# A change to a kernel

A Trainium2 kernel in raw Bass. Each change is traced through the code before it is run; then its result is given, and at the end why.

## The inputs

From the reference program:

~~~python
D_MODEL = 2048
BATCH = 1
SEQ = 256
DEPTH = 1
DEC_BATCH = 8
DEC_SEQ = 4
PAST_LEN = 256
PAGE_SIZE = 128
HEAD_DIM = 128
N_HEADS_TOTAL = D_MODEL // HEAD_DIM
N_HEADS_B = N_HEADS_TOTAL // 2
N_GROUPS_A = N_HEADS_TOTAL - N_HEADS_B
W_B = N_HEADS_B * HEAD_DIM
W_A = N_GROUPS_A * HEAD_DIM
D_MIX = W_A + W_B
CHUNK = 128
MOBA_BLOCK = 256
MOBA_TOPK = 3
MOBA_GATHER_ROWS = 64
NUM_BUCKETS = 32
MAX_DISTANCE = 1024
CONV_W = 3
D_FF = ((8 * D_MODEL // 3 + 127) // 128) * 128
ALPHA = (2 * DEPTH) ** 0.25
BETA = (8 * DEPTH) ** -0.25
LN_EPS = 1e-5
NEG_INF = -1e30
kernel_name = 'hymba_gmlp_moba_convffn_decoder_step'
_drawn_inputs = setup_inputs
def setup_inputs(seed: int = 0) -> dict:
    key = jax.random.key(seed)
    ks = jax.random.split(key, 32)
    f32 = jnp.float32
    n_pages = PAST_LEN // PAGE_SIZE
    n_used = DEC_BATCH * n_pages
    n_phys = n_used + max(1, n_used // 4)
    def nrm(k, shape, s):
        return jax.random.normal(k, shape, f32) * s
    page_table = jax.random.permutation(ks[0], n_phys)[:n_used].reshape(DEC_BATCH, n_pages).astype(jnp.int32)
    return {
        'x_prompt': nrm(ks[1], (BATCH, SEQ, D_MODEL), 1.0),
        'x_sample': nrm(ks[2], (DEC_BATCH, DEC_SEQ, D_MODEL), 1.0),
        'cache_k': nrm(ks[3], (DEPTH, n_phys, PAGE_SIZE, N_HEADS_B, HEAD_DIM), 1.0),
        'cache_v': nrm(ks[4], (DEPTH, n_phys, PAGE_SIZE, N_HEADS_B, HEAD_DIM), 1.0),
        'state_ffn_conv': nrm(ks[5], (DEPTH, DEC_BATCH, CONV_W - 1, 2 * D_FF), 1.0),
        'page_table': page_table,
        'c_prompt': nrm(ks[6], (BATCH, D_MODEL), 1.0),
        'c_sample': nrm(ks[7], (DEC_BATCH, D_MODEL), 1.0),
        'w_ada': nrm(ks[8], (DEPTH, D_MODEL, 6 * D_MODEL), 0.5 * D_MODEL ** -0.5),
        'b_ada': nrm(ks[9], (DEPTH, 6 * D_MODEL), 0.02),
        'w_in': nrm(ks[10], (DEPTH, D_MODEL, 3 * W_B + 2 * W_A), D_MODEL ** -0.5),
        'ln_sgu_g': 1.0 + nrm(ks[11], (DEPTH, W_A), 0.1),
        'ln_sgu_b': nrm(ks[12], (DEPTH, W_A), 0.02),
        'w_s': nrm(ks[13], (DEPTH, N_GROUPS_A, CHUNK, CHUNK), CHUNK ** -0.5),
        'b_s': 1.0 + nrm(ks[14], (DEPTH, N_GROUPS_A, CHUNK), 0.1),
        'rel_bias': nrm(ks[15], (NUM_BUCKETS, N_HEADS_B), 0.5),
        'norm_a_g': 1.0 + nrm(ks[16], (DEPTH, W_A), 0.1),
        'norm_b_g': 1.0 + nrm(ks[17], (DEPTH, W_B), 0.1),
        'w_out': nrm(ks[18], (DEPTH, D_MIX, D_MODEL), BETA * D_MIX ** -0.5),
        'ln1_g': 1.0 + nrm(ks[19], (DEPTH, D_MODEL), 0.1),
        'ln1_b': nrm(ks[20], (DEPTH, D_MODEL), 0.02),
        'w_up': nrm(ks[21], (DEPTH, D_MODEL, 2 * D_FF), D_MODEL ** -0.5),
        'w_conv': nrm(ks[22], (DEPTH, CONV_W, 2 * D_FF), CONV_W ** -0.5),
        'b_conv': nrm(ks[23], (DEPTH, 2 * D_FF), 0.02),
        'w_down': nrm(ks[24], (DEPTH, D_FF, D_MODEL), BETA * D_FF ** -0.5),
        'ln2_g': 1.0 + nrm(ks[25], (DEPTH, D_MODEL), 0.1),
        'ln2_b': nrm(ks[26], (DEPTH, D_MODEL), 0.02),
    }
def setup_inputs(seed=0):
    import zlib
    import numpy as np
    out = dict(_drawn_inputs(seed))
    spreads = {}
    factors = {'ln_sgu_b': 2.905,
     'b_s': 6.115,
     'norm_a_g': 5.522,
     'norm_b_g': 5.584,
     'ln1_b': 2.878,
     'b_conv': 8.0,
     'ln2_b': 2.907}
    for name, (base, spread) in spreads.items():
        noise = np.random.default_rng([zlib.crc32(name.encode()), seed]).standard_normal(out[name].shape)
        drawn = base * np.exp(spread * noise) if base else spread * noise
        out[name] = __import__('jax').numpy.asarray(drawn.astype(out[name].dtype))
    for name, factor in factors.items():
        out[name] = (out[name] * factor).astype(out[name].dtype)
    return out
~~~

## The kernel

This version passes the check below. Parts that the changes do not touch are left out, as marked.

~~~python
import math
from contextlib import ExitStack
import concourse.bass as bass
import numpy as np
from concourse import mybir
F32 = mybir.dt.float32
F32R = mybir.dt.float32r
I32 = mybir.dt.int32
ALU = mybir.AluOpType
ACT = mybir.ActivationFunctionType
AX = mybir.AxisListType
P = 128
D = 2048
SEQ = 256
NSEQ, TOK = 8, 4
SAMP = NSEQ * TOK
ROWS = SEQ + SAMP
HEADS = 8
# ... lines 19 to 21 left out
KT = D // P
FT = FF // P
BUCKETS, MAXDIST = 32, 1024
# ... lines 25 to 31 left out
OUT_BANKS = (2, 3, 6, 7)
MODS = 9
# ... lines 34 to 57 stand in the diff
C_ALL = 608
REL_MAX = PAST + TOK - 1
REL_N = REL_MAX + 1 + 127
def buckets(n):
    nf = np.maximum(n, 1).astype(np.float32)
    half = BUCKETS // 2
# ... lines 64 to 78 left out
    hot = np.zeros((BUCKETS + 1, REL_N), np.float32)
# ... lines 80 to 84 left out
        self.eng, self.sem, self.n, self.it, self.per, self.start = eng, sem, 0, None, 0, 0
    def link(self, ins):
        self.n += 1
        ins.then_inc(self.sem, 1)
        self.eng.wait_ge(self.sem, self.n if self.it is None else self.it * self.per + self.n)
    def enter(self, it, per):
        self.it, self.per, self.start = it, per, self.n
    def leave(self, iterations):
        assert self.n - self.start == self.per, (self.n - self.start, self.per)
        self.n += self.per * (iterations - 1)
        self.it = None
def decoder_layer_program(nc, io, n_phys):
    with ExitStack() as ctx:
# ... lines 98 to 100 left out
        def place(name, shape, dt=F32, over=None):
            nonlocal top
            size = (4 * int(np.prod(shape[1:])) + 31) // 32 * 32
            offset = top if over is None else over
            if over is None:
                top += size
            assert offset + size <= SBUF_BYTES - 32, (name, offset + size)
            return nc.alloc_sbuf_tensor_at(name, shape, dt, offset=base + offset), offset
        T = KT * ROWS
        xT, _ = place("xT", [P, T])
        hH, o_h = place("hH", [P, T], F32R)
        hL, _ = place("hL", [P, T], F32R)
        modT, _ = place("modT", [P, 96 * MODS])
        vec, _ = place("vec", [P, V_ALL])
        cst, _ = place("cst", [P, C_ALL])
        ones, _ = place("ones", [P, P])
        cT, _ = place("cT", [P, KT * 32])
        raw, _ = place("raw", [P, RING * SLAB])
        wH, _ = place("wH", [P, RING * SLAB], F32R)
        wL, _ = place("wL", [P, RING * SLAB], F32R)
        ada, _ = place("ada", [P, RING * 1024])
        adaS, _ = place("adaS", [P, 512])
# ... lines 123 to 125 left out
        small, _ = place("small", [P, 160])
        cw, _ = place("cw", [P, 16])
        pages, _ = place("pages", [1, 16], I32)
        S4, o_s4 = place("S4", [P, 4 * ROWS])
        RN, _ = place("RN", [P, 2 * ROWS], over=o_s4)
        region = top
        proj, o_proj = place("proj", [P, 40 * ROWS])
        o_va = o_proj + 4 * 32 * ROWS
        Vrm, o_v = place("Vrm", [P, 2 * 1024])
# ... lines 135 to 140 stand in the diff
        bvec, _ = place("bvec", [HEADS, 2 * REL_N], over=o_vn + 1632)
        RR, _ = place("RR", [P, 2 * ROWS], over=o_vas)
        VA, _ = place("VA", [P, 2 * 1024], over=o_va)
        Tm, _ = place("Tm", [P, 2 * 512], over=o_s4)
        Lp, _ = place("Lp", [P, 2 * 384], over=o_va)
        Pp, _ = place("Pp", [P, 2 * 384], over=o_va + 3072)
        PTp, _ = place("PTp", [P, 2 * 384], over=o_va + 6144)
        TB, _ = place("TB", [P, HEADS * 256], over=o_h)
        BS, _ = place("BS", [P, 1024], over=o_h + 8192)
        Ls, _ = place("Ls", [P, 2 * ROWS], over=o_h + 8192)
        SBi, _ = place("SBi", [P, 2 * ROWS], over=o_h + 12288)
        E4, _ = place("E4", [P, 2 * TOK], over=o_h + 14592)
        Qm, _ = place("Qm", [P, 2 * 256], over=o_h + 14624)
        PTs, _ = place("PTs", [P, 4 * P], over=o_h + 16672)
        PN, _ = place("PN", [SAMP, 2 * P], over=o_h + 18720)
        KV, _ = place("KV", [P, 2 * 2048], over=o_h + 20480)
        SG, _ = place("SG", [P, 1024], over=o_s4)
        SH, _ = place("SH", [P, 1024], over=o_past)
        PTm, _ = place("PTm", [P, 2 * 512], over=o_ws)
        OS, _ = place("OS", [P, 2 * P], over=o_bd)
        top = region
        ffH, _ = place("ffH", [P, 16 * ROWS], F32R)
        ffL, _ = place("ffL", [P, 16 * ROWS], F32R)
        U, _ = place("U", [P, 4 * UW])
        CV, o_cv = place("CV", [P, 4 * CW])
        SA, o_sa = place("SA", [P, 2 * CW])
        Ff, _ = place("Ff", [P, 2 * ROWS])
        E, _ = place("E", [P, 2 * FT * 18])
        DG, _ = place("DG", [P, 6 * P], over=o_cv)
        H2, _ = place("H2", [P, 4 * ROWS], over=o_sa)
        ps = ctx.enter_context(nc.psum_tensor("ps", [P, 8, 512], F32))
        bias_rows = nc.dram_tensor("bias_rows", [2 * HEADS, REL_N], F32, kind="Internal").ap()
        ident = cst[:, C_ID:C_ID + P]
        def sem(name):
# ... lines 175 to 180 stand in the diff
        tile_done = sem("tile_done")
        ada_used = sem("ada_used")
# ... lines 183 to 191 stand in the diff
        bvec_stored = sem("bvec_stored")
        sgu_in, table_in = sem("sgu_in"), sem("table_in")
        var_ready, va_sd, va_ready, gm_ready = sem("var_ready"), sem("va_sd"), sem("va_ready"), sem("gm_ready")
        logit_ready, exp_ready, prob_ready = sem("logit_ready"), sem("exp_ready"), sem("prob_ready")
        kv_in, kv_used = [sem("kv_in0"), sem("kv_in1")], sem("kv_used")
        qm_ready, ptm_ready, pages_in, tails_stored = sem("qm_ready"), sem("ptm_ready"), sem("pages_in"), sem("tails_stored")
        s_logit, s_exp, s_prob = sem("s_logit"), sem("s_exp"), sem("s_prob")
# ... lines 199 to 209 left out
        taken, done = [1] * 5 + [0] * 3, [0] * 8
        JOBS = {}
        def take(pe, job, bank, it=0, per=0):
            if taken[bank]:
                pe.wait_ge(bank_free[bank], taken[bank] + it * per)
            JOBS[job] = (bank, done[bank], taken[bank], per)
            taken[bank] += 1
            return ps[:, bank, :]
        def fill(ins, job):
            done[JOBS[job][0]] += 1
            ins.then_inc(bank_full[JOBS[job][0]], 1)
        def filled(eng, job, it=0):
            bank, n, _, per = JOBS[job]
            eng.wait_ge(bank_full[bank], n + 1 + it * per)
            return ps[:, bank, :]
        def release(ins, job):
            ins.then_inc(bank_free[JOBS[job][0]], 1)
        def released(eng, job, it=0):
            bank, _, n, per = JOBS[job]
            eng.wait_ge(bank_free[bank], n + 1 + it * per)
        def tile(t, k, lo=0, hi=ROWS):
            return t[:, k * ROWS + lo:k * ROWS + hi]
        def tiles(t, k, n, lo=0, hi=ROWS):
            if isinstance(k, int):
                v = t[:, k * ROWS:(k + n) * ROWS]
            else:
                v = t[:, bass.ds(k * ROWS, n * ROWS)]
            return v.rearrange("p (k c) -> p k c", k=n)[:, :, lo:hi]
        def spread(ap, *dims):
            return bass.AP(ap.tensor, ap.offset, [list(ap.ap[0])] + [list(d) for d in dims])
        def mods(k, n):
            if isinstance(k, int):
                v = modT[:, k * MODS:(k + n) * MODS]
            else:
                v = modT[:, bass.ds(k * MODS, n * MODS)]
            return (spread(v, [MODS, n], [0, SEQ]),
                    spread(v.rearrange("p (k c) -> p k c", k=n)[:, :, 1:MODS], [MODS, n], [1, NSEQ], [0, TOK]))
        def by_seq(v, n):
            return v.rearrange("p k (n t) -> p k n t", t=TOK)
# ... lines 249 to 256 left out
        def _(pe):
            def products(s, i, rhs_hi, rhs_lo, banks, first, last, ktiles=2, taking=None):
                pe.wait_ge(split_done, s + 1)
                n = len(banks)
                for t in range(n):
                    for kk in range(ktiles):
                        w = (i % RING) * SLAB + (kk * n + t) * P
                        start, stop = first and kk == 0, last and kk == ktiles - 1
                        if start:
                            taking(t)
                        out = ps[:, banks[t], 0:ROWS]
                        nc.tensor.matmul(out, wH[:, w:w + P], rhs_lo(kk), start=start, stop=False)
                        nc.tensor.matmul(out, wL[:, w:w + P], rhs_hi(kk), start=False, stop=False)
                        mm = nc.tensor.matmul(out, wH[:, w:w + P], rhs_hi(kk), start=False, stop=stop)
                        if kk == ktiles - 1 and t == n - 1:
# ... lines 272 to 279 stand in the diff
                    o = slot * 1024 + 256 * c
# ... lines 281 to 333 stand in the diff
                    job, n = ("v", r, hg), P if r < 2 else SAMP
                    b = take(pe, job, 3 * hg + r)
                    for h in range(4):
                        mm = nc.tensor.transpose(b[0:n, h * P:(h + 1) * P], tile(proj, 16 + 4 * hg + h, r * P, r * P + n), ident)
# ... lines 338 to 359 left out
            for g in range(HEADS):
                mm = nc.tensor.matmul(b[:, g * SAMP:(g + 1) * SAMP], VAs[0:SAMP, g * P:(g + 1) * P],
# ... lines 362 to 368 stand in the diff
                mm = nc.tensor.matmul(b[32 * hq:32 * hq + 32, hh * SAMP:(hh + 1) * SAMP], tile(proj, h, SEQ, ROWS),
                                      tile(proj, 8 + h, SEQ, ROWS), start=True, stop=True)
# ... lines 371 to 377 left out
                fill(nc.tensor.matmul(b[:, P:3 * P], q(P, 2 * P), k(0, 2 * P), start=True, stop=True), ("S", h))
# ... lines 379 to 449 left out
            for h in range(HEADS):
                hh, hq = divmod(h, 4)
                mm = nc.tensor.matmul(ps[32 * hq:32 * hq + 32, hh, 0:P], PN[0:SAMP, hh * P + 32 * hq:hh * P + 32 * hq + 32],
                                      Vn[0:SAMP, h * P:(h + 1) * P], start=False, stop=True)
# ... lines 454 to 460 stand in the diff
            b = take(pe, "OT", 5)
# ... lines 462 to 493 left out
            def up_group(s, i0, job, it, per, halves=2, units=None):
                banks = [0, 1, 2, 3] if halves == 2 else [0, 2]
                for j in range(8):
                    pe.wait_ge(h2_ready, j // 2 + 1)
                    products(s + j, i0 + j, lambda kk: tile(hH, 2 * j + kk), lambda kk: tile(hL, 2 * j + kk),
# ... lines 499 to 505 stand in the diff
            for ph in range(3):
                if ph == 0:
# ... lines 508 to 514 stand in the diff
                    with pe.Fori(0, 4) as g:
                        up_group(g * 8 + S_UP[0] + 32, 0, ("up", 0, "c"), g, 1)
# ... lines 517 to 543 left out
        def _(sp):
            def load(s, source, index, slot, cols=SLAB):
                if not isinstance(s, int) or s >= RING:
                    sp.wait_ge(split_done, s - RING + 1)
# ... lines 548 to 577 stand in the diff
                if s < S_OUT + 12:
                    load_ada(A_GATE + 20 + s - S_OUT, s % RING)
# ... lines 580 to 607 left out
        def _(act):
            def eps_col(i):
                return small[:, 140 + i:141 + i]
            def hi(s, n4, slot, cols=SLAB):
                act.wait_ge(raw_in[slot], n4 * 16 + 16)
                if not isinstance(s, int) or s >= RING:
                    act.wait_ge(used, s - RING + 1)
                o = slot * SLAB
                nc.scalar.activation(wH[:, o:o + cols], raw[:, o:o + cols], ACT.Copy).then_inc(hi_done, 1)
# ... lines 617 to 651 stand in the diff
                nc.scalar.activation(v, v, ACT.Gelu_apprx_tanh).then_inc(gelu_ready, 1)
# ... lines 653 to 657 left out
            nc.scalar.activation(small[:, 42:45], spread(small[:, 37:38], [2, 3]), ACT.Sqrt, bias=eps_col(0)).then_inc(va_sd, 1)
            act.wait_ge(gm_ready, 1)
            act.wait_ge(kv_stored, 16)
            nc.scalar.activation(tiles(proj, 16, 8), tiles(proj, 24, 8), ACT.Square).then_inc(sq_ready, 1)
            def root(a):
                job = ("sum a", "sum b")[a]
                b = filled(act, job)
                release(nc.scalar.activation(RR[:, a * ROWS:(a + 1) * ROWS], b[:, 0:ROWS], ACT.Sqrt, scale=1.0 / 1024, bias=eps_col(0)), job)
# ... lines 666 to 672 stand in the diff
                    act.wait_ge(logit_ready, h + 1)
# ... lines 674 to 693 left out
            for hh in range(2):
                e = nc.scalar.activation(Ls[:, hh * ROWS:(hh + 1) * ROWS], Ls[:, hh * ROWS:(hh + 1) * ROWS], ACT.Exp,
                                         bias=small[:, 58 + hh:59 + hh], accum_out=small[:, 60 + hh:61 + hh])
# ... lines 697 to 699 left out
            b = filled(act, "s PT")
            release(nc.scalar.activation(PTs[:, :], b, ACT.Copy), "s PT")
# ... lines 702 to 708 stand in the diff
            nc.scalar.activation(tiles(proj, 8, 8), tiles(proj, 0, 8), ACT.Square).then_inc(sq_ready, 1)
# ... lines 710 to 771 left out
            def up_silu(G, gg, halves=2):
# ... lines 773 to 776 left out
                nc.scalar.activation(tiles(ffH, gg * 2, halves), tiles(Ff, 0, halves), ACT.Copy).then_inc(ffH_ready, 1)
            for ph in range(3):
                s0, td, G0 = S_UP[ph], TD_UP[ph], GROUPS_BEFORE[ph]
                if ph == 0:
                    with act.Fori(0, 2) as u:
# ... lines 782 to 788 stand in the diff
                            if i % 8 == 0:
# ... lines 790 to 828 left out
        def _(dve):
            steps = Steps(dve, dve_step)
            vec_tt, vec_ts, vec_stt = nc.vector.tensor_tensor, nc.vector.tensor_scalar, nc.vector.scalar_tensor_tensor
            def lo(s, slot, cols=SLAB):
# ... lines 833 to 848 stand in the diff
                    for base_tile in bases:
# ... lines 850 to 865 stand in the diff
            nc.vector.memset(ones[:, :], 1.0)
            nc.vector.memset(small[:, :], 1.0)
            steps.link(nc.vector.memset(cw[:, :], 0.0))
            nc.vector.memset(small[:, 140:141], EPS)
# ... lines 870 to 916 stand in the diff
            vec_tt(w, w, spread(cst[:, C_TRI:C_TRI + P], [0, HEADS], [1, P]), ALU.mult)
            w = bd[:, :].rearrange("p (g t) -> p g t", g=HEADS)
# ... lines 919 to 964 left out
            def own_queries(n):
# ... lines 966 to 968 left out
                vec_tt(q, tiles(proj, 0, 8, SEQ, ROWS), spread(cst[:, C_M32 + n * SAMP:C_M32 + n * SAMP + 1], [0, HEADS], [1, SAMP]),
                       ALU.mult).then_inc(qm_ready, 1)
            own_queries(0)
            own_queries(1)
            steps.link(vec_tt(sbn, sbn, spread(cst[:, C_MN:C_MN + 1], [0, 2], [TOK, NSEQ], [1, TOK]), ALU.add))
# ... lines 974 to 980 stand in the diff
                return spread(vec[:, at:at + KT], [1, KT], [0, MODS])
# ... lines 982 to 1070 left out
                    out_step(2 + n)
            for hh in range(2):
# ... lines 1073 to 1079 stand in the diff
            out_step(13)
            invert_root(1)
# ... lines 1082 to 1252 left out
                centre(b4, 1)
        @block.gpsimd
# ... lines 1255 to 1269 stand in the diff
                pool.dma_start(at[:, :], bass.AP(io[name].tensor, 0, [[0, P], [1, 1024]])).then_inc(sgu_in, 16)
            load_rows(SG, "sgu_g")
# ... lines 1272 to 1344 left out
def kernel(**inputs):
# ... lines 1346 to 1348 left out
    f = np.ascontiguousarray
    def rows_t(p, s):
# ... lines 1351 to 1358 stand in the diff
    tile_of = lambda k: slice(k * P, (k + 1) * P)
    def slab(w, ks, ns):
# ... lines 1361 to 1366 left out
    down = [(2 * j, g) for g in range(4) for j in range(8)] + [(16 + 2 * j, g) for g in range(4) for j in range(8)] + \
           [(32 + 2 * j, g) for g in range(4) for j in range(5)]
# ... lines 1369 to 1380 stand in the diff
    taps = np.concatenate([a["w_conv"][0], a["b_conv"]], 0).reshape(4, 2 * FT, P).transpose(2, 1, 0).reshape(P, -1)
    vec = np.concatenate([col(a["b_ada"]), col(a["ln1_g"]), col(a["ln1_b"]), col(a["norm_a_g"]), col(a["norm_b_g"]),
# ... lines 1383 to 1387 left out
    cst, hot = shape_constants()
# ... lines 1389 to 1405 left out
    io = {k: nc.dram_tensor(k, v.shape, mybir.dt.from_np(v.dtype), kind="ExternalInput").ap() for k, v in arrays.items()}
# ... lines 1407 to 1417 left out
    half = HEADS * P
# ... lines 1419 to 1422 left out
~~~

## The check

Each version is built for the chip and then run in the instruction-level simulator with its race detector on. The run must end, and the outputs must be finite and agree with the reference within bounds. A version can fail by a data race, a semaphore race, a deadlock, NaN or inf, wrong values, a read of memory that it has not written, or a refusal by the build. The simulator fills memory that was never written with NaN and refuses most reads of bytes that still belong to an earlier tile. The race detector takes semaphore waits and drains, with what follows from them, as order. Queue order serves between TensorE's matmuls and transposes, except in the row-tile case below; on another engine it does not order a compute instruction's write after an earlier compute instruction's read, whatever the distance. It also counts as data races, when nothing orders them, two engines on one PSUM bank and 32-partition quadrant, reads included; two matmuls from different row tiles of one tiling mode into one bank and quadrant; and two Pool instructions in which different Q7 cores both read or both write the same 16 partitions, the cores being counted from each operand's start partition. A wait on an engine's compute instruction covers its earlier compute instructions. Most reads of SBUF or PSUM bytes last written under another tensor's name are refused, padding included.

## Change 1, to the kernel above

~~~diff
--- before.py
+++ after.py
@@ -34,24 +34,34 @@
 SLAB = 2 * 4 * P
 RING = 4
 AHEAD = 3
-IN_GROUPS, IN_STEPS = 10, 20
+IN_GROUPS = 10
+CHUNKS = [(0, 2), (2, 4), (6, 4), (10, 6)]
+IN_SLABS = [(c, g, half) for c, (_, nk) in enumerate(CHUNKS) for g in range(IN_GROUPS) for half in range(nk // 2)]
+IN_N = len(IN_SLABS)
 UP_GROUPS = [8, 8, 5]
 S_IN = 0
-S_OUT = S_IN + 4 * IN_STEPS
+S_OUT = S_IN + IN_N
 S_UP = [S_OUT + 32, S_OUT + 128, S_OUT + 224]
 S_DN = [S_UP[0] + 64, S_UP[1] + 64, S_UP[2] + 48]
 def slab_columns(s):
     tail = S_UP[2] + 40 <= s < S_DN[2] or (s >= S_DN[2] and (s - S_DN[2]) % 6 == 5)
     return SLAB // 2 if tail else SLAB
-TD_IN, TD_OUT = 0, 3 * 40
+TD_OUT = 3 * 40
 TD_UP = [3 * 48, 3 * 60, 3 * 72]
 TD_DN = [3 * 56, 3 * 68, 3 * 77 + 1]
 GROUPS_BEFORE = [0, 8, 16]
 ADA_STEPS = 16
-ADA_PAIRS = [(1, 6), (2, 7), (3, 8)]
-ADA_SINGLES = [9, 4, 5, 10, 11]
-A_IN, A_LAST, A_GATE, A_UP = 16, 112, 128, 160
+A_GATE, A_UP = 128, 160
 G1, SH2, SC2, G2 = 32, 48, 64, 80
+HALF = 8
+MOD_UNITS = [(0, HALF, 0, 16), (8, 16, 2, 18), (24, 16, 6, 22), (40, 16, SH2, SH2 + 4), (56, 16, 10, 26), (72, HALF, 14, 30),
+             (80, 16, SH2 + 8, SH2 + 12), (96, 16, SC2, SC2 + 4), (112, 16, SC2 + 8, SC2 + 12)]
+Q_GATE, Q_UP = 9, 11
+PARTS = {0: (0,), 1: (1, 2), 2: (3, 4), 4: (5, 6), 5: (7,)}
+def ada_through(i):
+    return HALF if i < 0 else HALF + 2 * min(i + 1, 8) if i < 10 else min(24 + (i - 9) * 8 // 5, A_GATE)
+UNIT_END = {q: min(i for i in range(-1, IN_N) if ada_through(i) >= a + n) for q, (a, n, _, _) in enumerate(MOD_UNITS)}
+TURN_AT = {UNIT_END[q] + (q > 1): q for q in range(len(MOD_UNITS))}
 V_ADA, V_G1, V_B1, V_NA, V_NB, V_G2, V_B2, V_CONV = 0, 96, 112, 128, 136, 144, 160, 176
 V_ALL = V_CONV + 4 * 2 * FT
 C_ID, C_TRI, C_M32, C_MP, C_MN, C_BD = 0, 128, 256, 512, 544, 576
@@ -135,6 +145,7 @@
         Vn, o_vn = place("Vn", [SAMP, 1024])
         VAs, o_vas = place("VAs", [SAMP, 1024])
         mix, _ = place("mix", [P, 32 * ROWS], F32R, over=o_proj)
+        adaX, _ = place("adaX", [P, 4 * 1024], over=o_proj + 4 * 24 * ROWS)
         H32, _ = place("H32", [P, 4 * ROWS], over=o_v)
         hot, _ = place("hot", [BUCKETS + 1, REL_N], over=o_vn)
         rbias, _ = place("rbias", [BUCKETS + 1, HEADS], over=o_vn + 1568)
@@ -175,6 +186,7 @@
             return ctx.enter_context(nc.semaphore(name))
         raw_in = [sem(f"raw_in{i}") for i in range(RING)]
         ada_in = [sem(f"ada_in{i}") for i in range(RING)]
+        adaX_in = [sem(f"adaX_in{i}") for i in range(4)]
         hi_done = sem("hi_done")
         split_done = sem("split_done")
         used = sem("used")
@@ -183,9 +195,9 @@
         bank_full = [sem(f"bank_full{i}") for i in range(8)]
         bank_free = [sem(f"bank_free{i}") for i in range(8)]
         dve_step = sem("dve_step")
-        small_in, bias_in, gate_in, past_in = sem("small_in"), sem("bias_in"), sem("gate_in"), sem("past_in")
+        small_in, rest_in, bias_in, gate_in, past_in = sem("small_in"), sem("rest_in"), sem("bias_in"), sem("gate_in"), sem("past_in")
         x_in, x_rest_in, c_in = sem("x_in"), sem("x_rest_in"), sem("c_in")
-        c_silu, proj_zeroed = sem("c_silu"), sem("proj_zeroed")
+        c_silu = sem("c_silu")
         adaS_ready = sem("adaS_ready")
         h32_ready, hH_ready, h_ready = sem("h32_ready"), sem("hH_ready"), sem("h_ready")
         proj_ready, gelu_ready = sem("proj_ready"), sem("gelu_ready")
@@ -272,8 +284,8 @@
                             mm.then_inc(used, 1)
                         elif stop:
                             mm.then_inc(tile_done, 1)
-            def ada_slab(a, slot, turn, k, copies, bank=6):
-                if k == 0 and not (isinstance(copies, int) and copies == 0):
+            def ada_slab(slot, turn, k, copies, bank=6):
+                if k == 0:
                     pe.wait_ge(adaS_ready, copies)
                 pe.wait_ge(ada_in[slot], turn * 16 + 16)
                 for c in range(4):
@@ -281,53 +293,62 @@
                     mm = nc.tensor.matmul(ps[32 * c:32 * c + 32, bank, 0:256], cT[:, 32 * k:32 * k + 32],
                                           ada[:, o:o + 256], start=(k == 0), stop=(k == ADA_STEPS - 1))
                 mm.then_inc(ada_used, 1)
-            def ada_turn(copies, job, it=0, per=0, parts=1, bank=7):
+            def ada_half_slab(buf, o, j, bank):
+                for kk in range(2):
+                    k = 2 * j + kk
+                    for c in range(4):
+                        mm = nc.tensor.matmul(ps[32 * c:32 * c + 32, bank, 0:P], cT[:, 32 * k:32 * k + 32],
+                                              buf[:, o + 512 * kk + P * c:o + 512 * kk + P * (c + 1)], start=(k == 0), stop=(k == ADA_STEPS - 1))
+                mm.then_inc(ada_used, 1)
+            def ada_next(a):
+                q = max(u for u in range(len(MOD_UNITS)) if MOD_UNITS[u][0] <= a)
+                first, n, _, _ = MOD_UNITS[q]
+                bank, k = 5 + q % 2, a - first
+                if n == HALF:
+                    if k == 0:
+                        pe.wait_ge(adaS_ready, q - 1)
+                    pe.wait_ge(ada_in[a % RING], (a // RING - 1) * 16 + 16)
+                    ada_half_slab(ada, (a % RING) * 1024, k, bank)
+                else:
+                    ada_slab(a % RING, a // RING - 1, k, max(q - 1, 0), bank)
+            def ada_turn(copies, job, it=0, per=0, blocks=2, bank=7):
                 pe.wait_ge(adaS_ready, copies + 1)
                 b = take(pe, job, bank, it, per)
-                for j in range(2 * parts):
+                for j in range(blocks):
                     mm = nc.tensor.transpose(b[:, j * P:(j + 1) * P], adaS[:, j * P:(j + 1) * P], ident)
                 fill(mm, job)
+            pe.wait_ge(c_silu, 1)
+            for j in range(4):
+                pe.wait_ge(ada_in[j], 16)
+                ada_half_slab(ada, j * 1024, j, 5)
+            for j in range(4):
+                pe.wait_ge(adaX_in[j], 16)
+                ada_half_slab(adaX, j * 1024, 4 + j, 5)
             pe.wait_ge(small_in, 16 * 2)
-            pe.wait_ge(bias_in, 32)
-            b = take(pe, "bias", 5)
-            fill(nc.tensor.matmul(b[0:HEADS, 0:REL_N], rbias[:, :], hot[:, :], start=True, stop=True), "bias")
-            pe.wait_ge(c_silu, 1)
-            for k in range(ADA_STEPS):
-                ada_slab(k, k % RING, k // RING, k, 0)
-            ada_turn(0, ("turn", 0))
-            def w_in_quarter(kg, it, loop):
-                pe.wait_ge(h_ready, kg + 1)
-                for i in range(IN_STEPS):
-                    g, half = divmod(i, 2)
-                    banks = [(4 * g + t) % 5 for t in range(4)]
-                    def rhs(src):
-                        def at(kk):
-                            if loop:
-                                return src[:, bass.ds((kg * 4 + 2 * half + kk) * ROWS, ROWS)]
-                            return tile(src, kg * 4 + 2 * half + kk)
-                        return at
-                    products(kg * IN_STEPS + i, i, rhs(hH), rhs(hL), banks, half == 0, half == 1,
-                             taking=lambda t: take(pe, ("in", loop, 4 * g + t), banks[t], it, 8))
-                    if i < ADA_STEPS:
-                        if loop:
-                            for part in range(2):
-                                a = 2 * i + part
-                                ada_slab(kg * 32 + (A_IN + a), a % RING, kg * 8 + (A_IN + a) // RING, i, kg + 1, 5 + part)
-                        else:
-                            ada_slab(A_LAST + i, i % RING, (A_LAST + i) // RING, i, 4)
-                    if i == ADA_STEPS:
-                        ada_turn(kg + 1, ("turn in", loop), it, 1, parts=2 if loop else 1)
-            with pe.Fori(0, 3) as kg:
-                w_in_quarter(kg, kg, True)
-            for bank in range(5):
-                taken[bank] += 2 * 8
-            taken[7] += 2
-            done[7] += 2
-            w_in_quarter(3, 0, False)
+            ada_turn(0, ("turn", 0), blocks=1)
+            for i, (c, g, half) in enumerate(IN_SLABS):
+                k0, nk = CHUNKS[c]
+                k = k0 + 2 * half
+                if g == 0:
+                    pe.wait_ge(h_ready, k // 2 + 1)
+                banks = [(4 * g + t) % 5 for t in range(4)]
+                products(i, i, lambda kk: tile(hH, k + kk), lambda kk: tile(hL, k + kk), banks, half == 0, half == nk // 2 - 1,
+                         taking=lambda t: take(pe, ("in", c, 4 * g + t), banks[t]))
+                for a in range(ada_through(i - 1), ada_through(i)):
+                    if a == MOD_UNITS[2][0]:
+                        released(pe, "bias")
+                    ada_next(a)
+                if i in TURN_AT:
+                    q = TURN_AT[i]
+                    ada_turn(q, ("turn", q), blocks=1 if MOD_UNITS[q][1] == HALF else 2)
+                if i == 2:
+                    pe.wait_ge(bias_in, 32)
+                    b = take(pe, "bias", 5)
+                    fill(nc.tensor.matmul(b[0:HEADS, 0:REL_N], rbias[:, :], hot[:, :], start=True, stop=True), "bias")
             def ada_slabs(unit, first, last):
                 for k in range(first, last):
                     a = A_GATE + ADA_STEPS * (unit - 4) + k
-                    ada_slab(a, k % RING, a // RING, k, unit + 1, 6 if unit == 4 else 5)
+                    ada_slab(k % RING, a // RING - 1, k, unit - 4 + Q_GATE, 6 if unit == 4 else 5)
             pe.wait_ge(proj_ready, 1)
             for hg in range(2):
                 for r in range(3):
@@ -362,7 +383,7 @@
                                       bd[0:SAMP, g * SAMP:(g + 1) * SAMP], start=True, stop=True)
             fill(mm, "gate decode")
             ada_slabs(4, 14, 16)
-            ada_turn(5, ("turn", 4))
+            ada_turn(Q_GATE, ("turn", "gate", 0))
             b = take(pe, "S new", 3)
             for h in range(HEADS):
                 hh, hq = divmod(h, 4)
@@ -454,7 +475,7 @@
                 if h == 3:
                     fill(mm, "O 0")
             fill(mm, "O 1")
-            ada_turn(6, ("turn", 5), bank=4)
+            ada_turn(Q_GATE + 1, ("turn", "gate", 1), bank=4)
             out_slabs(9, 11)
             released(pe, "O 0")
             released(pe, "O 1")
@@ -499,7 +520,7 @@
                              banks, j == 0, j == 7, taking=lambda t: take(pe, (job, banks[t]), banks[t], it, per))
                     if units is not None:
                         k = i0 + j
-                        ada_slab(units * 16 + (A_UP + k), k % RING, units * 4 + (A_UP + k) // RING, k, units + 7)
+                        ada_slab(k % RING, units * 4 + ((A_UP + k) // RING - 1), k, units + Q_UP)
             def after_loop(banks, per, iterations):
                 for bank in banks:
                     taken[bank] += per * (iterations - 1)
@@ -508,7 +529,7 @@
                     with pe.Fori(0, 2) as u:
                         up_group(u * 16 + S_UP[0], 0, ("up", 0, "a"), u, 2, units=u)
                         up_group(u * 16 + S_UP[0] + 8, 8, ("up", 0, "b"), u, 2, units=u)
-                        ada_turn(u + 7, ("turn up",), u, 1)
+                        ada_turn(u + Q_UP, ("turn up",), u, 1)
                     after_loop(range(4), 2, 2)
                     after_loop([7], 1, 2)
                     done[7] += 1
@@ -548,30 +569,31 @@
                 src = source[bass.ds(index, 1), :, :].rearrange("a p c -> (a p) c") if not isinstance(index, int) else source[index, :, :]
                 sp.dma_start(raw[:, slot * SLAB:slot * SLAB + cols], src).then_inc(raw_in[slot], 16)
             def load_ada(a, slot):
-                if not isinstance(a, int) or a >= RING:
+                if isinstance(a, int) and a < HALF + RING:
+                    sp.wait_ge(ada_used, a - HALF + 1)
+                else:
                     sp.wait_ge(ada_used, a - RING + 1)
                 src = io["w_ada"][bass.ds(a, 1), :, :].rearrange("a p c -> (a p) c") if not isinstance(a, int) else io["w_ada"][a, :, :]
                 sp.dma_start(ada[:, slot * 1024:(slot + 1) * 1024], src).then_inc(ada_in[slot], 16)
-            for k in range(ADA_STEPS):
-                if k >= 13:
-                    load(k - 13, io["w_in"], k - 13, k - 13)
-                load_ada(k, k % RING)
-            load(AHEAD, io["w_in"], AHEAD, AHEAD)
-            with sp.Fori(0, 3) as kg:
-                for i in range(1, IN_STEPS + 1):
-                    if i <= ADA_STEPS:
-                        for a in (2 * i - 2, 2 * i - 1):
-                            load_ada(kg * 32 + (A_IN + a), a % RING)
-                    s = kg * IN_STEPS + (i + AHEAD)
-                    load(s, io["w_in"], s, (i + AHEAD) % RING)
-            for i in range(1, IN_STEPS + 1):
-                if i <= ADA_STEPS:
-                    load_ada(A_LAST + i - 1, (i - 1) % RING)
-                s = 3 * IN_STEPS + i + AHEAD
+            for a in range(4):
+                sp.dma_start(ada[:, a * 1024:(a + 1) * 1024], io["w_ada"][a, :, :]).then_inc(ada_in[a], 16)
+            for a in range(4):
+                sp.dma_start(adaX[:, a * 1024:(a + 1) * 1024], io["w_ada"][4 + a, :, :]).then_inc(adaX_in[a], 16)
+            for s in range(RING):
+                load(s, io["w_in"], s, s)
+            issued = HALF
+            for i in range(-1, IN_N):
+                upto = min(ada_through(i - 2) + RING, A_GATE)
+                for a in range(issued, upto):
+                    load_ada(a, a % RING)
+                issued = max(issued, upto)
+                s = i + 5
                 if s < S_OUT:
                     load(s, io["w_in"], s, s % RING)
-                else:
+                elif s < S_OUT + RING:
                     load(s, io["w_out"], s - S_OUT, s % RING)
+            for a in range(issued, A_GATE):
+                load_ada(a, a % RING)
             for k in range(24):
                 load_ada(A_GATE + k, k % RING)
             for s in range(S_OUT + 4, S_UP[0]):
@@ -617,35 +639,44 @@
             def hi_ahead(s0, n0, i):
                 j = i + AHEAD
                 hi(s0 + j, n0 + j // RING, j % RING)
-            def ada_copy(copies, upto, parts=1, bank=6, turned=None):
+            def ada_copy(copies, upto, bank=6, turned=None, cols=256):
                 act.wait_ge(ada_used, upto)
                 if not isinstance(copies, int) or copies > 0:
                     act.wait_ge(bank_full[7], copies if turned is None else turned)
-                nc.scalar.activation(adaS[:, 0:256 * parts].rearrange("p (a c) -> p a c", a=parts), ps[:, bank + 1 - parts:bank + 1, 0:256], ACT.Copy).then_inc(adaS_ready, 1)
-            def h_hi(kg):
-                act.wait_ge(h32_ready, kg + 1)
-                nc.scalar.activation(tiles(hH, kg * 4, 4), tiles(H32, 0, 4), ACT.Copy).then_inc(hH_ready, 1)
+                nc.scalar.activation(adaS[:, 0:cols], ps[:, bank, 0:cols], ACT.Copy).then_inc(adaS_ready, 1)
+            def h_hi(p):
+                act.wait_ge(h32_ready, p + 1)
+                nc.scalar.activation(tiles(hH, 2 * p, 2), tiles(H32, p % 2 * 2, 2), ACT.Copy).then_inc(hH_ready, 1)
             act.dma_start(cT[:, :], io["cT"][:, :]).then_inc(c_in, 16)
-            act.dma_start(xT[:, 0:4 * ROWS], io["xT"][:, 0:4 * ROWS]).then_inc(x_in, 16)
+            act.dma_start(xT[:, 0:2 * ROWS], io["xT"][:, 0:2 * ROWS]).then_inc(x_in, 16)
             act.wait_ge(c_in, 16)
             nc.scalar.activation(cT[:, :], cT[:, :], ACT.Silu).then_inc(c_silu, 1)
-            for s in range(AHEAD):
-                hi(s, 0, s)
-            act.dma_start(xT[:, 4 * ROWS:], io["xT"][:, 4 * ROWS:]).then_inc(x_rest_in, 16)
-            ada_copy(0, A_IN)
+            ada_copy(0, HALF, bank=5, cols=P)
+            hi(0, 0, 0)
+            hi(1, 0, 1)
             h_hi(0)
-            hi_ahead(0, 0, 0)
-            with act.Fori(0, 3) as kg:
-                for i in range(1, IN_STEPS + 1):
-                    hi_ahead(kg * IN_STEPS, kg * 5, i)
-                    if i == ADA_STEPS + 1:
-                        h_hi(kg + 1)
-                    if i == ADA_STEPS:
-                        ada_copy(kg + 1, kg * 32 + (A_IN + 32), parts=2)
-            for i in range(1, IN_STEPS + 1):
-                hi_ahead(3 * IN_STEPS, 15, i)
-                if i == ADA_STEPS:
-                    ada_copy(4, A_GATE)
+            act.dma_start(xT[:, 2 * ROWS:], io["xT"][:, 2 * ROWS:]).then_inc(x_rest_in, 16)
+            hi(2, 0, 2)
+            for i in range(IN_N + 1):
+                hi_ahead(0, 0, i)
+                if i in TURN_AT and TURN_AT[i] > 1:
+                    q = TURN_AT[i]
+                    a, n, _, _ = MOD_UNITS[q]
+                    ada_copy(q, a + n, bank=5 + q % 2, cols=P if n == HALF else 256)
+                if i < IN_GROUPS:
+                    for t in range(4):
+                        k = 4 * i + t
+                        if t < 3:
+                            act.wait_ge(tile_done, 3 * i + t + 1)
+                        else:
+                            act.wait_ge(used, i + 1)
+                        release(nc.scalar.activation(tile(proj, k), ps[:, k % 5, 0:ROWS], ACT.Copy), ("in", 0, k))
+                if i == UNIT_END[1]:
+                    ada_copy(1, MOD_UNITS[1][0] + ADA_STEPS)
+                for late in (1, 2):
+                    parts = PARTS.get(TURN_AT.get(i - late), ())
+                    if len(parts) >= late:
+                        h_hi(parts[late - 1])
             act.wait_ge(proj_ready, 1)
             for k in (32, 24):
                 v = proj[:, k * ROWS:(k + 8) * ROWS]
@@ -666,7 +697,7 @@
             def mix_hi_at(k):
                 act.wait_ge(m_ready, k // 4 + 1)
                 nc.scalar.activation(mix_hi(k), mixed(k), ACT.Copy, scale=vec[:, V_NA + k:V_NA + k + 1]).then_inc(mH_ready, 1)
-            ada_copy(5, A_GATE + 16)
+            ada_copy(Q_GATE, A_GATE + 16)
             act.wait_ge(va_stored, 16)
             for h in range(HEADS + 1):
                 if h < HEADS:
@@ -702,7 +733,7 @@
             for n in range(3, 12):
                 out_step(n)
                 if n == 9:
-                    ada_copy(6, A_UP, bank=5)
+                    ada_copy(Q_GATE + 1, A_UP, bank=5)
             b = filled(act, "OT")
             release(nc.scalar.activation(tiles(proj, 0, 8, SEQ, ROWS), b[:, 0:256].rearrange("p (h c) -> p h c", h=8), ACT.Copy), "OT")
             released(act, "OT")
@@ -782,7 +813,7 @@
                         for i in range(1, 17):
                             half = i // 8 - 1
                             if i == 16:
-                                ada_copy(u + 7, u * 16 + (A_UP + 16), turned=u + JOBS[("turn up",)][1])
+                                ada_copy(u + Q_UP, u * 16 + (A_UP + 16), turned=u + JOBS[("turn up",)][1])
                             if i % 8 == 0:
                                 up_rows(u * 2 + half, ("up", 0, "ab"[half]), u, u * 16 + (s0 + i - 1), u * 6 + (td + 3 * half))
                             hi_ahead(u * 16 + s0, u * 4 + s0 // 4, i)
@@ -833,16 +864,20 @@
                 dve.wait_ge(hi_done, s + 1)
                 o = slot * SLAB
                 vec_tt(wL[:, o:o + cols], raw[:, o:o + cols], wH[:, o:o + cols].bitcast(F32), ALU.subtract).then_inc(split_done, 1)
-            def mod_finish(job, bases, it=0, gate=False):
-                def entries(t, base_tile, n, at=0):
+            def mod_finish(job, bases, it=0, gate=False, n=4):
+                def entries(t, base_tile, w, at=0):
                     if isinstance(base_tile, int):
-                        return t[:, at + base_tile * n:at + (base_tile + 4) * n]
-                    return t[:, bass.ds(base_tile * n + at, 4 * n)]
+                        return t[:, at + base_tile * w:at + (base_tile + n) * w]
+                    return t[:, bass.ds(base_tile * w + at, n * w)]
                 b = filled(dve, job, it)
                 for q, base_tile in enumerate(bases):
-                    src = spread(b[:, 64 * (q % 2) + 256 * (q // 2):64 * (q % 2) + 256 * (q // 2) + 1], [32, 2], [P, 2], [1, MODS])
-                    ins = vec_tt(spread(entries(modT, base_tile, MODS), [2 * MODS, 2], [MODS, 2], [1, MODS]), src,
-                                 spread(entries(vec, base_tile, 1, V_ADA), [2, 2], [1, 2], [0, MODS]), ALU.add)
+                    if n == 2:
+                        ins = vec_tt(spread(entries(modT, base_tile, MODS), [MODS, 2], [1, MODS]), spread(b[:, 64 * q:64 * q + 1], [32, 2], [1, MODS]),
+                                     spread(entries(vec, base_tile, 1, V_ADA), [1, 2], [0, MODS]), ALU.add)
+                    else:
+                        ins = vec_tt(spread(entries(modT, base_tile, MODS), [2 * MODS, 2], [MODS, 2], [1, MODS]),
+                                     spread(b[:, 64 * q:64 * q + 1], [32, 2], [P, 2], [1, MODS]),
+                                     spread(entries(vec, base_tile, 1, V_ADA), [2, 2], [1, 2], [0, MODS]), ALU.add)
                 release(ins, job)
                 released(dve, job, it)
                 if gate:
@@ -850,16 +885,17 @@
                         v = entries(modT, base_tile, MODS)
                         ins = vec_ts(v, v, 1.0 / ALPHA, None, ALU.mult)
                     steps.link(ins)
-            def modulate(dst, src, scale_tile, shift_tile, k, done):
-                dp, dd = tiles(dst, 0, 4, 0, SEQ), by_seq(tiles(dst, 0, 4, SEQ, ROWS), 4)
-                scale, shift = mods(scale_tile, 4), mods(shift_tile, 4)
-                vec_tt(dp, tiles(src, k, 4, 0, SEQ), scale[0], ALU.mult)
-                steps.link(vec_tt(dd, by_seq(tiles(src, k, 4, SEQ, ROWS), 4), scale[1], ALU.mult))
+            def modulate(p):
+                slot, k = p % 2 * 2, 2 * p
+                dp, dd = tiles(H32, slot, 2, 0, SEQ), by_seq(tiles(H32, slot, 2, SEQ, ROWS), 2)
+                scale, shift = mods(16 + k, 2), mods(k, 2)
+                vec_tt(dp, tiles(xT, k, 2, 0, SEQ), scale[0], ALU.mult)
+                steps.link(vec_tt(dd, by_seq(tiles(xT, k, 2, SEQ, ROWS), 2), scale[1], ALU.mult))
                 vec_tt(dp, dp, shift[0], ALU.add)
-                vec_tt(dd, dd, shift[1], ALU.add).then_inc(done, 1)
-            def h_lo(kg):
-                dve.wait_ge(hH_ready, kg + 1)
-                vec_tt(tiles(hL, kg * 4, 4), tiles(H32, 0, 4), tiles(hH, kg * 4, 4).bitcast(F32), ALU.subtract).then_inc(h_ready, 1)
+                vec_tt(dd, dd, shift[1], ALU.add).then_inc(h32_ready, 1)
+            def h_lo(p):
+                dve.wait_ge(hH_ready, p + 1)
+                vec_tt(tiles(hL, 2 * p, 2), tiles(H32, p % 2 * 2, 2), tiles(hH, 2 * p, 2).bitcast(F32), ALU.subtract).then_inc(h_ready, 1)
             for bank in range(5):
                 dve.sem_inc(bank_free[bank], 1)
             dve.sem_inc(conv_ready, 2)
@@ -870,47 +906,48 @@
             nc.vector.memset(small[:, 141:142], EPS / ALPHA ** 2)
             dve.wait_ge(small_in, 16 * 2)
             for scale_at in (V_ADA + 16, V_ADA + SC2):
-                vec_ts(vec[:, scale_at:scale_at + 16], vec[:, scale_at:scale_at + 16], 1.0, None, ALU.add)
-            b = filled(dve, "bias")
-            nc.vector.tensor_copy(bvec[:, 0:REL_N], spread(b[0:HEADS, REL_N - 1:REL_N], [-1, REL_N]))
-            release(nc.vector.tensor_copy(bvec[:, REL_N:2 * REL_N], b[0:HEADS, 0:REL_N]), "bias")
-            released(dve, "bias")
-            for s in range(AHEAD):
-                lo(s, s)
-            mod_finish(("turn", 0), (0, 16))
+                ins = vec_ts(vec[:, scale_at:scale_at + 16], vec[:, scale_at:scale_at + 16], 1.0, None, ALU.add)
+            steps.link(ins)
+            mod_finish(("turn", 0), (0, 16), n=2)
             dve.wait_ge(x_in, 16)
-            modulate(H32, xT, 16, 0, 0, h32_ready)
+            modulate(0)
+            lo(0, 0)
             h_lo(0)
-            dve.wait_ge(proj_zeroed, 1)
-            dve.wait_ge(x_rest_in, 16)
-            def w_in_quarter(kg, it, loop):
-                for i in range(1, IN_STEPS + 1):
-                    if i % 2 == 0:
-                        lo(kg * IN_STEPS + (i + AHEAD), (i + AHEAD) % RING)
-                    if i == ADA_STEPS + 2 and loop:
-                        h_lo(kg + 1)
-                    if i % 2:
-                        g = i // 2
+            lo(1, 1)
+            lo(2, 2)
+            for i in range(IN_N + 1):
+                if i < IN_N:
+                    c, g, half = IN_SLABS[i]
+                    if c and half == CHUNKS[c][1] // 2 - 1:
                         for t in range(4):
+                            k = 4 * g + t
                             if t < 3:
-                                dve.wait_ge(tile_done, kg * 30 + (TD_IN + 3 * g + t + 1))
+                                dve.wait_ge(tile_done, 3 * (IN_GROUPS * c + g) + t + 1)
                             else:
-                                dve.wait_ge(used, kg * IN_STEPS + (i + 1))
-                            k = 4 * g + t
-                            release(vec_tt(tile(proj, k), ps[:, k % 5, 0:ROWS], tile(proj, k), ALU.add), ("in", loop, k))
-                        lo(kg * IN_STEPS + (i + AHEAD), (i + AHEAD) % RING)
-                    if i == ADA_STEPS:
-                        if loop:
-                            mod_finish(("turn in", loop), (kg * 4 + 4, kg * 4 + 20, kg * 8 + SH2, kg * 8 + (SH2 + 4)), it)
-                            modulate(H32, xT, kg * 4 + 20, kg * 4 + 4, kg * 4 + 4, h32_ready)
-                        else:
-                            mod_finish(("turn in", loop), (SC2 + 8, SC2 + 12), it)
-            lo(AHEAD, AHEAD)
-            with dve.Fori(0, 3) as kg:
-                steps.enter(kg, 1)
-                w_in_quarter(kg, kg, True)
-                steps.leave(3)
-            w_in_quarter(3, 0, False)
+                                dve.wait_ge(used, i + 1)
+                            release(vec_tt(tile(proj, k), ps[:, k % 5, 0:ROWS], tile(proj, k), ALU.add), ("in", c, k))
+                if i < IN_N:
+                    lo(i + AHEAD, (i + AHEAD) % RING)
+                for late in (1, 2):
+                    parts = PARTS.get(TURN_AT.get(i - late), ())
+                    if len(parts) >= late:
+                        h_lo(parts[late - 1])
+                    if late == 1 and len(parts) == 2:
+                        modulate(parts[1])
+                if i in TURN_AT and i >= 0:
+                    q = TURN_AT[i]
+                    _, n, first, second = MOD_UNITS[q]
+                    mod_finish(("turn", q), (first, second), n=2 if n == HALF else 4)
+                    if q == 1:
+                        dve.wait_ge(x_rest_in, 16)
+                    if q in PARTS:
+                        modulate(PARTS[q][0])
+                if i == 4:
+                    b = filled(dve, "bias")
+                    nc.vector.tensor_copy(bvec[:, 0:REL_N], spread(b[0:HEADS, REL_N - 1:REL_N], [-1, REL_N]))
+                    release(nc.vector.tensor_copy(bvec[:, REL_N:2 * REL_N], b[0:HEADS, 0:REL_N]), "bias")
+            dve.wait_ge(rest_in, 32)
+            lo(S_OUT + AHEAD, AHEAD)
             nc.vector.memset(small[:, 159:160], 0.0).then_inc(proj_ready, 1)
             dve.wait_ge(gate_in, 32)
             w = wsT[:, :].rearrange("p (g t) -> p g t", g=HEADS)
@@ -974,7 +1011,7 @@
             b = filled(dve, "S new")
             release(vec_stt(spread(Ls[:, PAST:PAST + 1], [ROWS, 2], [1, SAMP]), spread(b[:, 0:1], [SAMP, 2], [1, SAMP]), SCALE,
                             spread(SBi[:, PAST:PAST + 1], [ROWS, 2], [1, SAMP]), ALU.mult, ALU.add), "S new")
-            mod_finish(("turn", 4), (G1, G1 + 4), gate=True)
+            mod_finish(("turn", "gate", 0), (G1, G1 + 4), gate=True)
             def all_mods(k):
                 return modT[:, k * MODS:(k + KT) * MODS].rearrange("p (k c) -> p k c", k=KT)
             def columns(at):
@@ -1073,7 +1110,7 @@
                 b = filled(dve, f"O {hh}")
                 release(nc.vector.tensor_copy(OS[:, hh * P:(hh + 1) * P], b[:, 0:P]), f"O {hh}")
             out_step(10)
-            mod_finish(("turn", 5), (G1 + 8, G1 + 12), gate=True)
+            mod_finish(("turn", "gate", 1), (G1 + 8, G1 + 12), gate=True)
             out_step(11)
             accumulate_out(2)
             out_step(12)
@@ -1255,15 +1292,17 @@
         def _(pool):
             copy = nc.gpsimd.tensor_copy
             pool.sem_inc(tails_ready, 1)
-            pool.dma_start(cst[:, :], io["cst"][:, :]).then_inc(small_in, 16)
-            pool.dma_start(vec[:, :], io["vec"][:, :]).then_inc(small_in, 16)
+            pool.dma_start(cst[:, 0:P], io["cst"][:, 0:P]).then_inc(small_in, 16)
+            pool.dma_start(vec[:, 0:V_G1], io["vec"][:, 0:V_G1]).then_inc(small_in, 16)
+            pool.wait_ge(h32_ready, 1)
             pool.dma_start(hot[:, :], io["hot"][:, :]).then_inc(bias_in, 16)
             pool.dma_start(rbias[:, :], io["rbias"][:, :]).then_inc(bias_in, 16)
             pool.dma_start(pages[:, :], io["pages"][:, :]).then_inc(pages_in, 16)
-            nc.gpsimd.memset(proj[:, :], 0.0).then_inc(proj_zeroed, 1)
+            pool.dma_start(cst[:, P:], io["cst"][:, P:]).then_inc(rest_in, 16)
+            pool.dma_start(vec[:, V_G1:], io["vec"][:, V_G1:]).then_inc(rest_in, 16)
             released(pool, "bias")
             pool.dma_start(bias_rows[:, :].rearrange("(a h) c -> h a c", a=2), bvec[:, :].rearrange("h (a c) -> h a c", a=2)).then_inc(bvec_stored, 16)
-            pool.wait_ge(h32_ready, 2)
+            pool.wait_ge(h32_ready, 4)
             pool.dma_start(wsT[:, :], io["wsT"][:, :]).then_inc(gate_in, 16)
             pool.dma_start(bd[:, :], io["bd"][:, :]).then_inc(gate_in, 16)
             def load_rows(at, name):
@@ -1351,8 +1390,8 @@
         x = np.concatenate([p.reshape(SEQ, -1), s.reshape(SAMP, -1)], 0)
         return f(x.T.reshape(-1, P, ROWS).transpose(1, 0, 2).reshape(P, -1))
     w_in = a["w_in"][0].reshape(KT, P, 4 * IN_GROUPS, P)
-    w_in_s = f(np.stack([w_in[4 * kg + 2 * half:4 * kg + 2 * half + 2, :, 4 * g:4 * g + 4].transpose(1, 0, 2, 3).reshape(P, -1)
-                         for kg in range(4) for g in range(IN_GROUPS) for half in range(2)]))
+    w_in_s = f(np.stack([w_in[CHUNKS[c][0] + 2 * half:CHUNKS[c][0] + 2 * half + 2, :, 4 * g:4 * g + 4].transpose(1, 0, 2, 3).reshape(P, -1)
+                         for c, g, half in IN_SLABS]))
     w_out = a["w_out"][0]
     w_up = a["w_up"][0]
     w_down = a["w_down"][0]
@@ -1369,12 +1408,14 @@
     w_down_s = f(np.stack([slab(w_down, (k, k + 1), range(4 * g, 4 * g + 4)) for k, g in down]))
     w_down_tail = f(np.stack([slab(w_down, (FT - 1,), range(4 * g, 4 * g + 4)) for g in range(4)]))
     w_ada = a["w_ada"][0]
-    units = [[slice(512 * u, 512 * u + 512), slice(D + 512 * u, D + 512 * u + 512)] for u in range(4)] + \
-            [[slice(2 * D + 1024 * w, 2 * D + 1024 * w + 1024)] for w in range(8)]
-    ada_of = lambda u, k: np.concatenate([w_ada[tile_of(k), c] for c in units[u]], 1)
-    order = [(0, k) for k in range(KT)] + [(u, k) for pair in ADA_PAIRS for k in range(KT) for u in pair] + \
-            [(u, k) for u in ADA_SINGLES for k in range(KT)]
-    w_ada_s = f(np.stack([ada_of(u, k) for u, k in order]))
+    cols = lambda k, n: slice(k * P, (k + n) * P)
+    def ada_slab_of(unit, j):
+        _, n, first, second = unit
+        if n == HALF:
+            return np.concatenate([w_ada[tile_of(k), cols(t, 2)] for k in (2 * j, 2 * j + 1) for t in (first, second)], 1)
+        return np.concatenate([w_ada[tile_of(j), cols(t, 4)] for t in (first, second)], 1)
+    units = MOD_UNITS + [(0, ADA_STEPS, n, n + 4) for n in (G1, G1 + 8, G2, G2 + 8)]
+    w_ada_s = f(np.stack([ada_slab_of(u, j) for u in units for j in range(u[1])]))
     c = np.zeros((32, D), np.float32)
     c[:1], c[1:MODS] = a["c_prompt"], a["c_sample"]
     col = lambda v: v.reshape(-1, P).T
~~~

### Trace

1. Hunks, in order.
 - Constants: CHUNKS, IN_SLABS, MOD_UNITS, PARTS, `ada_through`, UNIT_END, TURN_AT.
 - `adaX` overlays proj; new semaphores `adaX_in` and `rest_in`; `proj_zeroed` goes.
 - PE: half-width ada slabs, unit q in bank 5 + q%2, turns in bank 7, and an unrolled w_in loop over 80 slabs with bias moved to i == 2.
 - Gate and up units are renumbered by Q_GATE = 9 and Q_UP = 11.
 - SP: new load order.
 - ACT: `h_hi(p)` per pair of tiles, and ACT evicts chunk 0.
 - DVE: `modulate(p)`, `h_lo(p)`, `mod_finish` with n=2, and evictions from chunk 1 on.
 - Pool: cst and vec are split, and the proj memset goes.
 - Host: w_in and w_ada are repacked.

2. Tables. IN_SLABS holds 10·(1+2+2+3) = 80 entries, so S_OUT stays 80. `ada_through`: -1→8, 0→10, 7→24, 10→25, 19→40, 74→128. UNIT_END for q = 0..8 is -1, 7, 19, 29, 39, 44, 54, 64, 74. `TURN_AT = {UNIT_END[q] + (q > 1): q}` has keys -1, 7, 20, 30, 40, 45, 55, 65, 75. The key -1 maps to unit 0.

3. Ada buffers. Slabs 0..3 fill `ada` and 4..7 fill `adaX`, so slab 8 is the second load of slot 0. PE waits (8//4-1)·16+16 = 32, which matches. For a = 8..11 SP waits `a - HALF + 1`, the slab that last used the slot; from 12 on it waits a-3. Gate slab 128 waits turn 31, consistent with a//4-1. `adaX` starts at 27648 in proj and ends at 44032, below 46080. ACT reaches its proj writes only after `ada_copy(0, HALF, ...)` waits ada_used 8, so adaX is already consumed.

4. Half-unit layout. The host packs 512 columns per k: two tiles of `first`, then two of `second`. PE places c = 0..3 at partitions 32c, 128 columns each. After the transpose, c sits at column 32c, and `b[:, 64 * q...]` with [32, 2] reads exactly that. Each quadrant's start flag clears its own quadrant's bits only, as the Trainium skill's PSUM page states. Full units keep the old mapping.

5. Banks. Could bias in bank 5 collide with unit 0 or 2? Unit 0 is read out before `ada_turn(0)`, which waits adaS_ready 1. Unit 2 starts at i = 10 behind `released(pe, "bias")`. Unit 8 in bank 5 is copied before the "v" transposes, since the turn at i = 75 waits adaS_ready 9. Copies 9 and 10 wait bank_full[7] at 9 and 10, the turns made by then.

6. w_in evictions. Chunk 0, i = 0: ACT waits tile_done 1, 2, 3 and used 1, then copies banks 0..3 into proj. At i = 9 it ends at tile_done 30 and used 10. Chunk 1, g = 0 ends at i = 11: DVE waits tile_done 31, 32, 33 and used 12. Last: i = 79, tile_done 118..120. Plain writes in chunk 0 replace the removed memset, so no unwritten proj is added to.

7. H32 reuse. modulate(2) rewrites slot 0 after h_lo(0), with the `steps.link` inside modulate(1) between them. modulate(3) rewrites slot 2 after h_lo(1), with the link of modulate(2) and the wait of mod_finish between. The DVE's own reads are closed for the intended sequence.

8. h_hi calls on ACT. Before the loop ACT runs `h_hi(0)`. In the loop, for i = 0 and late = 1, `parts = PARTS.get(TURN_AT.get(i - late), ())` looks up TURN_AT.get(-1). Is that key absent? By step 2 it is present and gives 0, and PARTS[0] = (0,). Since len(parts) = 1 ≥ 1, `h_hi(parts[late - 1])` is h_hi(0) a second time. No `i - late >= 0` test guards it; the `i >= 0` guard on DVE covers only the turn itself.

9. The same on DVE. `h_lo(0)` runs before the loop, and at i = 0 the identical lookup runs `h_lo(0)` again. Its `len(parts) == 2` test is false, so modulate is not repeated. hH_ready and h_ready each end up one ahead of the pair index.

10. Is the second rewrite ordered against its readers? ACT at i = 0 has waited `used` ≥ 1, so PE's slab 0 has finished. Slabs 1..9 are also chunk 0 and read hH tiles 0 and 1 through `tile(hH, k + kk)` with k = 0. Slab 1 waits split_done 2, which `lo(1, 1)` supplies before the DVE loop, and bank_free values. Its first tile takes bank 4, already free through `sem_inc`. Nothing in those waits depends on ACT's second h_hi(0), and that activation waits only h32_ready 1 after slab 0. So the ACT write of hH[0:2] and the PE reads in slab 1 are unordered. Equal values do not remove the race.

11. The hL copy has the same fault. DVE's second h_lo(0) waits `hH_ready` ≥ 1, met by the first increment. It writes hL tiles 0 and 1, which slabs 0 and 1 read, and reads hH while ACT may rewrite it. `lo(3)` before it needs only hi_done 4, not PE completion.

12. Later consequence. At i = 8, h_lo(1) waits hH_ready 2, already reached by the duplicate. ACT issues its hi for slab 11 first, then waits for slab 8's evictions, and only then runs h_hi(1). DVE's lo(11) needs only that hi, so h_lo(1) can read hH tiles 2 and 3 before they are written. Those bytes would be NaN. Chunk 1's waits of 2 and 3 on h_ready are also one pair early.

13. Remaining places. SP's last in-loop load is s = 83, followed by the loop from S_OUT+4. DVE's `lo(S_OUT + AHEAD, AHEAD)` completes slab 83. The late cst and vec columns are covered by `dve.wait_ge(rest_in, 32)` before proj_ready. No cycle appears at i = 7: lo(10) precedes mod_finish there, and ACT's copy needs only slabs PE has issued.

14. Weighing. The duplicate h_hi(0)/h_lo(0) from the -1 key gives unordered accesses to hH and hL around slabs 0 and 1, on every schedule. The unwritten read at i = 8 comes later and has the same root. A data race on hH or hL is the expected first failure, with the early read of unwritten bytes as the alternative.

Verdict before the run: it fails with a data race (chance of passing: 4 in 100).

### Result

The version failed with a data race.

~~~text
RaceCondition: Single-core race (core 0)
WRITE(hL_51) without proper synchronization with prior op READ(hL_51) which is PE instruction #84, but this WRITE is only synchronized with PE instructions through #65.
Prior Instruction I-211 :  PE Matmult wait:S[bank_free3]>=1 out=[dt.float32@ps_set+1536:[[4096, 128], [1, 288]]] in=[dt.float32r@hL_51_set:[[4608, 128], [1, 288]], dt.float32r@wH_58_set+384:[[4096, 128], [1, 128]]] start_tensor_calc=True stop_tensor_calc=False tile_size=(128, 128) tile_position=(0, 0) 
Current Instruction I-9794 : DVE TensorTensor wait:S[hH_ready]>=1 out=[dt.float32r@hL_51_set:[[4608, 128], [1, 576]]] in=[dt.float32@H32_76_set:[[1152, 128], [1, 576]], dt.float32@hH_50_set:[[4608, 128], [1, 576]]] op=AluOpType.subtract  update:S[h_ready]++1
~~~

## Trying a fix

Steps 8 and 9 found this. The refused WRITE(hL_51) is DVE's repeated `h_lo(0)`. PE #84 is slab 0's first matmul for t = 3, whereas #65 is `ada_turn(0)`. `PARTS[0]` serves only that accidental lookup, so dropping it cures both engines.

~~~diff
--- before.py
+++ after.py
@@ -58,5 +58,5 @@
              (80, 16, SH2 + 8, SH2 + 12), (96, 16, SC2, SC2 + 4), (112, 16, SC2 + 8, SC2 + 12)]
 Q_GATE, Q_UP = 9, 11
-PARTS = {0: (0,), 1: (1, 2), 2: (3, 4), 4: (5, 6), 5: (7,)}
+PARTS = {1: (1, 2), 2: (3, 4), 4: (5, 6), 5: (7,)}
 def ada_through(i):
     return HALF if i < 0 else HALF + 2 * min(i + 1, 8) if i < 10 else min(24 + (i - 9) * 8 // 5, A_GATE)
~~~

Pair 0 is then split only by the explicit calls before the loops, and `hH_ready` and `h_ready` count pairs 1 to 8 exactly. Pairs 1 and 2 are split at i = 8 and 9, before slabs 10 and 11 need them; the later pairs also come in time. Nothing else reads the removed entry. The remaining risk is a fault hidden further on, in the proj evictions or in left-out code that reuses H32's bytes. Chance of passing: 84 in 100.

The patched version passed the check.

The run confirms that the duplicate split was the only fault that stopped the check; the patched version was not run on a chip. The patch cures it: `h_hi(0)` and `h_lo(0)` now run once each, ahead of the loops, with no wait added and nothing of the change given up. The pairs are numbered 0 to 7, and `hH_ready` and `h_ready` now reach p + 1 at pair p, 8 in all. `TURN_AT` still holds the key -1, harmless while `PARTS` has no entry 0. The `i >= 0` test on DVE is always true, since its loop starts at 0.

## Why change 1 failed

The deciding rule, given by the check, is that a write after another engine's read needs a semaphore order. Before the change, `h_hi(0)` ran once before the loop and the loop ran only `h_hi(kg + 1)`; `h_lo` did the same, so no tile group was written twice. The rewrite likely stores equal values, but the extra `hH_ready` increment may let a chip compute with a wrong hL (not run).

The trace in hindsight. Steps 8, 9 and 11 decided it and hold: the -1 key repeats the split of pair 0, and the repeated hL write follows no wait that covers PE's reads in slab 0. The hH race of step 10 is real by the code but was not the one reported. The early read of step 12 follows from the same duplicate and was not run; the patched version lacks it, since each pair is counted once. Its pass also settles, for the simulator, the doubts on banks, ada slots and evictions closed in steps 3 to 7 and 13.

To carry over. When a change runs the first item before a loop and schedules later items through a lookup at an offset such as `i - late`, evaluate the lookup at the first iterations for keys below zero. Then check that each item runs once and that the semaphore counts still match its index.
